# A change to a kernel

A Trainium2 kernel in Tile. Each change is traced through the code before it is run; then its result is given, and at the end why.

## The inputs

From the reference program:

~~~python
D_MODEL = 1024
BATCH = 1
SEQ = 256
DEPTH = 2
GRID_W = 64
CTX_LEN = 256
N_MIXERS = 2
N_HEADS = 16
HEAD_DIM = D_MODEL // N_HEADS
NA_KH = 8
NA_KW = 16
NA_QCB = NA_KW
NA_KCB = 2 * NA_KW
WA_KV_HEADS = 4
WA_GROUPS = N_HEADS // WA_KV_HEADS
WA_WINDOW = 128
WA_BLOCK = 128
D_FF = 2816
FFN_RES = 0.5
ROPE_BASE = 10000.0
N_MOD = 9
ALPHA = (2 * DEPTH) ** 0.25
BETA = (8 * DEPTH) ** -0.25
LN_EPS = 1e-5
NEG_INF = -1e30
N_NA_LAYERS = (DEPTH + 1) // 2
N_WA_LAYERS = DEPTH // 2
SGU_HEADS = 4
SGU_HEAD_DIM = 64
SGU_W = SGU_HEADS * SGU_HEAD_DIM
CHUNK = 128
FNET_GROUPS = 4
FNET_GROUP_DIM = 64
FNET_W = FNET_GROUPS * FNET_GROUP_DIM
MLA_HEADS = 4
QK_NOPE_DIM = 128
QK_ROPE_DIM = 64
QK_DIM = QK_NOPE_DIM + QK_ROPE_DIM
V_DIM = 128
Q_LORA = 256
KV_LORA = 128
MLA_W = MLA_HEADS * V_DIM
Q_BLOCK = 128
ROPE_THETA = 10000.0
OFF_U = 0
OFF_V = OFF_U + SGU_W
OFF_F = OFF_V + SGU_W
OFF_Q = OFF_F + FNET_W
OFF_KV = OFF_Q + Q_LORA
OFF_KR = OFF_KV + KV_LORA
N_EXPERTS = 16
EPS = 1e-6
def setup_inputs(seed=0):
    out = dict(first_inputs(seed))
    for name, value in second_inputs(seed + 1).items():
        if name != "x":
            out[name + "_2"] = value
    return out
def setup_inputs(seed=0):
    import zlib
    import numpy as np
    out = dict(_drawn_inputs(seed))
    spreads = {}
    factors = {'ctx': 3.528,
     'b_mod': 7.356,
     'na_rpb': 8.0,
     'wa_sinks': 8.0,
     'ctx_2': 3.392,
     'b_ada_2': 4.233,
     'sgu_norm_2': 8.0,
     'b_sgu_2': 8.0,
     'q_lora_norm_2': 8.0,
     'kv_lora_norm_2': 8.0,
     'q_norm_2': 8.0,
     'k_norm_2': 8.0}
    for name, (base, spread) in spreads.items():
        noise = np.random.default_rng([zlib.crc32(name.encode()), seed]).standard_normal(out[name].shape)
        drawn = base * np.exp(spread * noise) if base else spread * noise
        out[name] = __import__('jax').numpy.asarray(drawn.astype(out[name].dtype))
    for name, factor in factors.items():
        out[name] = (out[name] * factor).astype(out[name].dtype)
    return out
~~~

## The kernel

This version passes the check below. Parts that the changes do not touch are left out, as marked.

~~~python
from contextlib import ExitStack
import numpy as np
import concourse.bacc as bacc
import concourse.bass as bass
import concourse.tile as tile
from concourse import mybir
from concourse.bass_utils import run_bass_kernel_spmd
F32 = mybir.dt.float32
F32R = mybir.dt.float32r
AF = mybir.ActivationFunctionType
ALU = mybir.AluOpType
AX = mybir.AxisListType.X
P = 128
D = 1024
KT = D // P
NT = 512
HALF = 256
FT = 22
FH = FT // 2
ALPHA = 4.0 ** 0.25
LN_EPS = 1e-5
RMS_EPS = 1e-6
NEG = -1e30
LOWEST = -3e38
QK_SCALE = 192.0 ** -0.5
BLK1 = [(0, l, c) for l in range(2) for c in range(9)]
BLK2 = [(1, l, c) for l in range(2) for c in range(6)]
CHUNKS = BLK1 + BLK2
CI = {c: i for i, c in enumerate(CHUNKS)}
PE_CHUNKS = [(0, 0, 0), (0, 0, 1)]
DV_CHUNKS = [c for c in CHUNKS if c not in PE_CHUNKS]
EARLY = 3
RING = 6, 7, 0, 1, 2, 3, 4, 5
FILLS = [(56, 72), (64, 32)]
def chunk_variants(ch):
    b, l, c = ch
    if l == 1 and ((b == 0 and c > 4) or (b == 1 and c > 1)):
        return (0,)
    return (0, 1)
def is_gate(ch):
    b, l, c = ch
    return c % 3 == 2
def constants():
# ... lines 44 to 52 left out
    out["ropeT"] = np.stack(
        [np.tile(cos64.T, (2, 1)), np.tile(sin64.T, (2, 1))], 1
# ... lines 55 to 80 left out
    out["iota"] = np.tile(np.arange(32, dtype=f), (P, 1))
# ... lines 82 to 87 left out
def lay_out(a):
    c = np.ascontiguousarray
    def kmajor(w):
        k = w.shape[-2] // P
        w = w.reshape(*w.shape[:-2], k, P, w.shape[-1])
        return np.swapaxes(w, -3, -2)
    def halves(w):
        w = kmajor(w)
        w = w.reshape(*w.shape[:-1], 2, 512)
        return c(np.moveaxis(w, -2, -4))
# ... lines 98 to 145 left out
    o["waqk"] = c(wqk.transpose(2, 1, 3, 0, 4)).reshape(5, P, 2 * KT * P)
    o["wav"] = c(kmajor(w[:, D + 256 :]))
    wo = a["wa_w_o"][0].reshape(16, 64, D)[order].reshape(D, D)
    o["wao"] = halves(wo)
# ... lines 150 to 177 left out
def build(nc, tc, a, out, es, probe=None, stop=None):
    V, S, G, T = nc.vector, nc.scalar, nc.gpsimd, nc.tensor
    uid = [0]
    def nm(s):
        uid[0] += 1
        return f"{s}_{uid[0]}"
    def pool(name, stack=es, space=None, side="left"):
        kw = {"space": space} if space else {"reuse_waits": "tile", "side": side}
        return stack.enter_context(tc.tile_pool(name=name, bufs=1, **kw))
    cst = pool("cst")
    per = pool("per")
    dn, fb = [None], [None]
    ps = pool("ps", space=bass.MemoryType.PSUM)
# ... lines 191 to 193 left out
    def set_banks(**kw):
        roles.clear()
        roles.update(kw)
    def bank(role):
        ids = roles[role]
        i = turn[role] = (turn.get(role, -1) + 1) % len(ids)
        return ps.tile([P, 512], F32, tag=f"p{ids[i]}", name=nm("p" + role))
    FFN_BANKS = dict(B=(0, 1, 2, 3), A=(4, 5, 6, 7), U0=(4, 5), U1=(6, 7), U2=(0, 1), G=(4, 5), U=(6, 7))
    ATT_BANKS = dict(
        L=(0, 1, 2, 3), B=(0, 1), R=(0, 1), T=(2, 3), A=(4, 5, 6, 7), S=(4, 5, 6), O=(7,),
        U0=(4, 5), U1=(6, 7),
    )
    MIX_BANKS = dict(U0=(4, 5, 6, 7), U1=(4, 5, 6, 7), A=(0, 1, 2, 3), B=(4, 5, 6, 7), H=(4, 5), T=(6, 7), S=(0, 1, 2, 3), O=(4, 5), R=(4, 5), L=(6, 7))
    EXP_BANKS = dict(
        A=(4, 5, 6, 7), B=(0, 1, 2, 3), R=(4, 5, 0, 1), X0=(2, 3), X1=(0, 1),
    )
    set_banks(**FFN_BANKS)
    def const(name, where=None):
        t = (where or cst).tile(list(a[name].shape), F32, name=nm(name))
        nc.sync.dma_start(t, a[name])
        return t
    def mm3(o, lh, ll, rh, rl, start, stop):
        T.matmul(o, lh, rh, start=start, stop=False)
        T.matmul(o, lh, rl, start=False, stop=False)
        T.matmul(o, ll, rh, start=False, stop=stop)
    last_dve = [None]
    ident = const("ident")
    x = [per.tile([P, D], F32, tag=f"x{t}", bufs=1, name=f"x{t}") for t in range(4)]
    mc = cst.tile([P, len(CHUNKS), 2, KT], F32, name="mc")
    def row():
        return dn[0].tile([P, D], F32, tag="raw", bufs=6, name=nm("raw"))
    def raw(src, shape):
        t = row()
        n = int(np.prod(shape))
        v = t[:, :n]
        if len(shape) == 2:
            v = v.rearrange("p (a b) -> p a b", b=shape[1])
        nc.sync.dma_start(v, src)
        return v
    def first_operand():
        new_u()
        uh, ul = uh_ul
        sc = cst.tile([P, 2, KT], F32, tag="affs", bufs=2, name=nm("affs"))
        tags = ["modw", "modw", "modw", "lnr0", "lnr1"]
        bufs = {"modw": 3, "lnr0": 1, "lnr1": 1}
        def modulation(j):
            b = bank("G")[:, :HALF]
            for hf in range(2):
                tag = tags[(2 * j + hf) % 5]
                w = fb[0].tile([P, 4, HALF], F32, tag=tag, bufs=bufs[tag], name=nm("wm"))
# ... lines 244 to 254 left out
            sb = dn[0].tile([P, 512], F32, tag="rt", bufs=2, name=nm("pes"))[:, :HALF]
# ... lines 256 to 265 left out
        def operand(j):
# ... lines 267 to 269 left out
            u32 = dn[0].tile([P, 2, HALF], F32, tag="u32", bufs=2, name=nm("u32"))
# ... lines 271 to 289 left out
    class Dense:
        def __init__(self, stack):
            weights, rest = pool(nm("dw"), stack), pool(nm("dn"), stack)
            self.of = dict.fromkeys(["raw"] + [f"w{i}" for i in range(4)], weights)
            self.rest = rest
        def tile(self, shape, dtype, tag, **kw):
            return self.of.get(tag, self.rest).tile(shape, dtype, tag=tag, **kw)
    def dense(stack):
        dn[0] = Dense(stack)
# ... lines 299 to 304 left out
    silc = fb[0].tile([P, KT, 32], F32, name="silc")
    V.memset(silc, 0.0)
    S.activation(silc[:, :, 0:2], ccol[:, :, 0:2], AF.Silu)
    halfneg = cst.tile([P, 8], F32, name="halfneg")
    last_dve[0] = V.memset(halfneg, -0.5)
    lncol = const("lncol", fb[0])
    zeros = fb[0].tile([P, HALF], F32, name="zeros")
    V.memset(zeros, 0.0)
    cb = {}
    def cond_rows(b):
        for v in range(2):
            t = fb[0].tile([P, D], F32, tag=f"cb{v}", name=nm("cb"))
            nc.scalar.dma_start(t, a["crow"][2 * b + v].partition_broadcast(P))
            S.activation(t, t, AF.Silu)
            cb[(b, v)] = t
    def filler():
        done_rows = set()
        for ch in DV_CHUNKS:
# ... lines 323 to 327 left out
            for j in range(KT):
                w = fb[0].tile([P, D], F32, tag="modw", bufs=3, name=nm("modw"))
                nc.sync.dma_start(w, src[:, j])
                with tc.issue_after(last_dve[0].ins):
                    for v in chunk_variants(ch):
                        junk = fb[0].tile([P, D], mybir.dt.bfloat16, tag="junk", name=nm("junk"))
# ... lines 334 to 347 left out
    def fill(n=1):
        for _ in range(n):
            ch = next(fill_it, None)
            if ch is None:
                if fill_at[0] is not None:
                    fill_done.add(fill_at[0])
                return False
            if fill_at[0] not in (None, ch):
                fill_done.add(fill_at[0])
            fill_at[0] = ch
        return True
    class Pace:
        def __init__(self, total, steps):
            self.total, self.steps, self.at, self.n = total, steps, 0, 0
        def __call__(self, w):
            self.at += w
            while self.n < self.total and self.n * self.steps < self.total * self.at:
                self.n += 1
                fill()
    def need(ch):
        if ch in PE_CHUNKS:
            return
        while ch not in fill_done:
            if not fill():
                break
    def mcol(ch, v, k):
        return mc[:, CI[ch], v, k : k + 1]
    def gate_scratch(ch, nv, role="B"):
        need(ch)
        n = nv * KT
        tb = bank(role)
        T.transpose(tb[:n, :P], mc[:, CI[ch], :nv].rearrange("p v k -> p (v k)"), ident)
        sb = per.tile([2 * KT, P], F32, tag="grs", bufs=1, name=nm("grs"))
        V.tensor_copy(sb[:n], tb[:n, :P])
        scr = dr.tile([nv, KT, P], F32, name=nm("gscr"))
        G.dma_start(scr.rearrange("v a b -> (v a) b"), sb[:n])
        return scr
    def gate_rows(ch, nv, scr=None):
        scr = gate_scratch(ch, nv) if scr is None else scr
        gates = {}
        for v in range(nv):
            gates[v] = per.tile([P, D], F32, tag=f"gate{v}", name=nm("gate"))
            row = scr[v : v + 1].rearrange("o a b -> o (a b)")
            G.dma_start(gates[v], row.to_broadcast([P, D]))
        return gates
    def split(src, on=V):
# ... lines 394 to 396 left out
        w = dn[0].tile([P, 2, 1024], F32R, tag=f"w{i}", bufs=1, name=nm("w"))
# ... lines 398 to 407 left out
    def new_u(n=NT):
        uh_ul[0] = dn[0].tile([P, KT, n], F32R, tag="uh", name=nm("uh"))
        uh_ul[1] = dn[0].tile([P, KT, n], F32R, tag="ul", name=nm("ul"))
    def to_u(src, v, sc, sh, uh, ul, role=None, c0=None):
        c0 = v * HALF if c0 is None else c0
        c1 = c0 + HALF
        for kk in range(KT // 2):
# ... lines 415 to 423 left out
            u32 = dn[0].tile([P, 2, HALF], F32, tag="u32", bufs=2, name=nm("u32"))
            for k2 in range(2):
# ... lines 426 to 428 left out
                )
            ks = slice(2 * kk, 2 * kk + 2)
            V.tensor_copy(uh[:, ks, c0:c1], u32)
            V.tensor_tensor(
                ul[:, ks, c0:c1], u32, uh[:, ks, c0:c1].bitcast(F32), ALU.subtract
            )
    def ffn_affine(b, l, c_sh, ln=None):
        sc = cst.tile([P, 2, KT], F32, tag="affs", bufs=2, name=nm("affs"))
        sh = cst.tile([P, 2, KT], F32, tag="affh", bufs=2, name=nm("affh"))
# ... lines 438 to 446 left out
        return (lambda v, k: sc[:, v, k : k + 1]), (lambda v, k: sh[:, v, k : k + 1])
    def project(units, lhs, toks, evac, tag="A", tail=1, each=None, between=None):
        units = list(units)
        banks = {}
        toks = list(toks)
        if tail == 4 and len(toks) == 2:
            tail = 2
        step = len(toks) // 2 if tail > 1 else 2
        pairs = [toks[i : i + step] for i in range(0, len(toks), step)]
        n_head = max(0, len(units) - tail)
        def run(i, w, ks, ts):
            wh, wl = w
            n = wh.shape[-1]
            for t in ts:
                if i == 0:
                    banks[t] = bank(tag)
                for kk, k in enumerate(ks):
                    lh, ll = lhs(k, t)
                    mm3(
                        banks[t][:, :n],
                        lh,
                        ll,
                        wh[:, kk],
                        wl[:, kk],
                        start=(i == 0 and kk == 0),
                        stop=(i == len(units) - 1 and kk == len(ks) - 1),
                    )
                if i == len(units) - 1:
                    evac(t, banks[t][:, :n])
        for i in range(n_head):
            w, ks = units[i]()
            run(i, w, ks, toks)
            if each:
                each()
        last = [units[i]() for i in range(n_head, len(units))]
        for j, ts in enumerate(pairs):
            if between:
                between(j)
            for i, (w, ks) in enumerate(last):
                run(n_head + i, w, ks, ts)
    def wunits(src, nk, per_split):
        n = int(src.shape[-1])
        def unit(s0, s1):
            return lambda: (split(raw(src[:, s0:s1], (s1 - s0, n))), range(s0, s1))
        return [unit(s0, min(nk, s0 + per_split)) for s0 in range(0, nk, per_split)]
    def residual(gates, coef, alpha, dh, add=G):
        def evac(t, y):
            sl = slice(dh * 512, dh * 512 + 512)
            tmp = dn[0].tile([P, 512], F32, tag="rt", bufs=2, name=nm("rt"))
            V.scalar_tensor_tensor(tmp, y, coef, gates[t // 2][:, sl], ALU.mult, ALU.mult)
            if alpha is None:
                add.tensor_tensor(x[t][:, sl], x[t][:, sl], tmp, ALU.add)
            else:
                V.scalar_tensor_tensor(
                    x[t][:, sl], x[t][:, sl], alpha, tmp, ALU.mult, ALU.add
                )
        return evac
    def ln_tile(t, st):
        mv = per.tile([P, 2], F32, tag="mv", bufs=4, name=nm("mv"))
        V.bn_aggr(mv, st)
        V.tensor_scalar(mv[:, 1:2], mv[:, 1:2], LN_EPS, None, ALU.add)
        root = G.tensor_tensor(mv[:, 1:2], mv[:, 1:2], halfneg[:, 0:1], ALU.pow)
        V.tensor_scalar(x[t], x[t], mv[:, 0:1], mv[:, 1:2], ALU.subtract, ALU.mult)
        return root
    def stats(t, dh, st):
        V.bn_stats(st[:, dh], x[t][:, dh * 512 : dh * 512 + 512])
    def ln_rows(ln):
        r = []
        for j in range(2):
            t = fb[0].tile([P, D], F32, tag=f"lnr{j}", name=nm("lnr"))
            G.dma_start(t, a["lnrow"][ln, j].partition_broadcast(P))
            r.append(t)
        return r
    def ln_finish(t, rows, eng=G):
        eng.tensor_tensor(x[t], x[t], rows[0], ALU.mult)
        eng.tensor_tensor(x[t], x[t], rows[1], ALU.add)
# ... lines 523 to 526 left out
        def part(v):
            roots = [ln_tile(t, sts[t]) for t in (2 * v, 2 * v + 1)]
            to_u(x, v, sc, sh, uh, ul)
            return roots[-1]
        last = part(0)
        def rest():
            with tc.issue_after((part(1) if len(toks) > 2 else last).ins):
                for t in toks:
                    ln_finish(t, rows)
        return rest
    def ffn(l, j, toks, rest, fills, beside=None):
# ... lines 538 to 542 left out
        with ExitStack() as st:
            gp = pool(nm("gp"), st)
            sts = {t: per.tile([P, 2, 6], F32, tag="st", bufs=8, name=nm("st")) for t in toks}
            c_sh = 0 if j == 0 else 6
            gates = None
            for fh in range(2):
# ... lines 549 to 551 left out
                def part(f, w, o, cols):
                    for k in range(KT):
                        mm3(
                            o[:, cols],
                            w[0][:, k],
                            w[1][:, k],
                            uh[:, k, cols],
                            ul[:, k, cols],
                            start=k == 0,
                            stop=k == KT - 1,
                        )
                def finish(f):
                    pa, pv = accs.pop(f)
                    sa = gp.tile([P, NT], F32, tag="sa", bufs=2, name=nm("sa"))
                    S.activation(sa[:, :n], pa[:, :n], AF.Silu)
                    V.tensor_tensor(sa[:, :n], sa[:, :n], pv[:, :n], ALU.mult)
                    gh = gp.tile([P, NT], F32R, tag="gh", bufs=FH, name=nm("gh"))
                    gl = gp.tile([P, NT], F32R, tag="gl", bufs=FH, name=nm("gl"))
                    S.activation(gh[:, :n], sa[:, :n], AF.Copy)
                    V.tensor_tensor(gl[:, :n], sa[:, :n], gh[:, :n].bitcast(F32), ALU.subtract)
                    gts[f % FH] = (gh, gl)
                def weights(f, on=V):
                    return [
                        split(raw(a["ffin"][fi, f, :, i * D : (i + 1) * D], (KT, P)), on)
                        for i in range(2)
                    ]
# ... lines 578 to 597 left out
                elif fh == 0:
                    lead = []
                    for f in fs[:2]:
                        ws = weights(f)
                        accs[f] = (bank("B"), bank("B"))
                        for i in range(2):
                            part(f, ws[i], accs[f][i], slice(0, HALF))
                        lead.append((f, ws))
                    rest()
                    for f, ws in lead:
                        if nv == 2:
                            for i in range(2):
                                part(f, ws[i], accs[f][i], slice(HALF, NT))
                        finish(f)
                    fs = fs[2:]
# ... lines 613 to 621 left out
                for dh in range(2):
                    if fh and dh and beside:
                        beside()
                    res = residual(gates, 0.5, ALPHA if fh == 0 else None, dh)
                    def evac(t, y):
                        res(t, y)
                        if fh == 1:
                            stats(t, dh, sts[t])
                    project(
                        wunits(a["ffout"][fi, fh, dh], FH, 2),
                        lambda k, t: tuple(g[:, t * P : t * P + P] for g in gts[k]),
                        toks,
                        evac,
                        tail=4 if fh and dh else 1,
                        each=lambda: pace(1),
# ... lines 637 to 649 left out
    def __init__(self, d):
        self.__dict__.update(d)
def first_block(env):
    e = Env(env)
    nc, a, V, S, G, T, nm, bank, per = e.nc, e.a, e.V, e.S, e.G, e.T, e.nm, e.bank, e.per
# ... lines 655 to 674 left out
    for j in range(2):
        rows.append(e.row())
        nc.scalar.dma_start(rows[j], a["lnrow"][5, j].partition_broadcast(P))
    for t in range(2):
        mv = e.per.tile([P, 2], F32, tag="mv", bufs=4, name=nm("mv"))
# ... lines 680 to 684 left out
def second_context(e):
    for t in (2, 3):
        e.nc.scalar.dma_start(e.x[t], e.a["ctx2"][(t - 2) * P : (t - 1) * P])
    sc, sh = e.ffn_affine(1, 0, 0)
    e.to_u({t: normed(e, e.row(), t) for t in (2, 3)}, 1, sc, sh, *e.uh_ul, role="U2")
    e.mix_affine[0] = sc, sh
def softmax_rows(e, pool, rows, sinks=None, scale=1.0):
    V, S, nm, per = e.V, e.S, e.nm, e.per
    n = len(rows)
    st = per.tile([P, 5, n], F32, tag="sm", bufs=6, name=nm("sm"))
    outs = []
    for i, (s, bias) in enumerate(rows):
        w = int(s.shape[-1])
        p = pool.tile(
# ... lines 699 to 712 left out
        else:
            V.tensor_reduce(m, s, AX, ALU.max)
        outs.append(p)
    V.tensor_scalar(st[:, 1], st[:, 0], -scale, None, ALU.mult)
    for i, ((s, bias), p) in enumerate(zip(rows, outs)):
        S.activation(p, s if bias is None else p, AF.Exp, bias=st[:, 1, i : i + 1],
                     scale=scale, accum_out=st[:, 3, i : i + 1])
# ... lines 720 to 728 left out
def transpose_probs(e, pt, outs, nkb):
    V, S, T = e.V, e.S, e.T
    for qt, p in enumerate(outs):
        b = e.bank("T").rearrange("p (a b) -> p a b", a=4)
        for kb in range(nkb):
            T.transpose(b[:, kb], p[:, kb * P : kb * P + P], e.ident)
        cp = V.tensor_copy if qt == 0 else S.copy
        cp(pt[:, :, qt * P : qt * P + P], b[:, :nkb])
ROWS = [slice(0, 64), slice(64, 128)]
def head_parts(e, pool, src, tag, scale, keys, bufs=1):
    V, S, nm = e.V, e.S, e.nm
    n = int(src.shape[-1])
    def tile(i):
        return pool.tile([P, n], F32R, tag=f"{tag}{i}", bufs=bufs, name=nm("hp"))
    hi = [tile(j) for j in range(2)]
    lo = tile(2) if keys else None
    for j in range(2):
        r, o = ROWS[j], ROWS[1 - j]
        S.activation(hi[j][r], src[r], AF.Copy, scale=scale)
        h = hi[j][r].bitcast(F32)
        if keys:
            V.tensor_copy(hi[j][o], hi[j][r])
            V.tensor_tensor(lo[r], src[r], h, ALU.subtract)
        else:
            V.scalar_tensor_tensor(hi[j][o], src[r], scale, h, ALU.mult, ALU.subtract)
    return hi, lo
def attend_rows(e, pool, q, k, bias, sinks, with_ctx):
    T = e.T
    kh, kl = k
    def dot(b, j, qc, kc):
        r = ROWS[j]
        T.matmul(b, q[j][:, qc], kh[j][:, kc], start=True, stop=False)
        T.matmul(b, q[j][r, qc], kl[r, kc], start=False, stop=True)
    lat, sk = [], []
    for j in range(2):
        for qt in range(2):
            b = e.bank("S")
            dot(b, j, slice(qt * P, qt * P + P), slice(0, NT))
            lat.append((b, bias(j, qt)))
            sk.append(sinks(j) if sinks else None)
    jobs = [(softmax_rows(e, pool, lat, sk if sinks else None), 0, 4)]
    if with_ctx:
        ctx = []
        for j in range(2):
            b = e.bank("S").rearrange("p (a b) -> p a b", a=2)
            for qt in range(2):
                c0 = HALF + qt * P
                dot(b[:, qt], j, slice(c0, c0 + P), slice(HALF, NT))
                ctx.append((b[:, qt], None))
        jobs.append((softmax_rows(e, pool, ctx), 2, 2))
    return jobs
def attend_values(e, jobs, v, vcol, o):
    T = e.T
    rs = ROWS
    for outs, k0, nkb in jobs:
        pts = []
        for j in range(2):
            pt = e.fb[0].tile([P, 4, HALF], F32, tag="modw", bufs=3, name=e.nm("pt"))
            transpose_probs(e, pt[:, :nkb], outs[2 * j : 2 * j + 2], nkb)
            pts.append(pt)
        c = slice(0, HALF) if k0 == 0 else slice(HALF, NT)
        for kb in range(nkb):
            for j in range(2):
                T.matmul(
                    o[rs[j], c], v[k0 + kb][:, vcol(j)], pts[j][:, kb],
                    start=kb == 0, stop=kb == nkb - 1, tile_position=(0, 64 * j),
                )
def head_outputs(e, pool, n):
    oh, ol = e.uh_ul
    kept = pool.tile([P, KT - 1, n], F32, name=e.nm("kept"))
    def split(k, o):
        e.S.activation(oh[:, k, :n], o, AF.Copy)
        e.V.tensor_tensor(ol[:, k, :n], o, oh[:, k, :n].bitcast(F32), ALU.subtract)
    def take(k, o):
        if k >= KT - 1:
            split(k, o)
            return
        e.V.tensor_copy(kept[:, k], o)
        if k == KT - 2:
            for i in range(KT - 1):
                split(i, kept[:, i])
    return take
def neighborhood(e, rest):
    nc, a, V, S, G, T, nm, per = e.nc, e.a, e.V, e.S, e.G, e.T, e.nm, e.per
    uh, ul = e.uh_ul
    with ExitStack() as st:
        pool = e.pool(nm("na"), st)
        take = head_outputs(e, pool, NT)
        def lhs(k, t):
            return uh[:, k, t * P : t * P + P], ul[:, k, t * P : t * P + P]
        def values(dh):
            v = [pool.tile([P, 512], F32, tag=f"v{t}", name=nm("v")) for t in range(4)]
            e.project(
                e.wunits(a["nav"][dh], KT, 2), lhs, range(4),
                lambda t, y: S.copy(v[t], y),
            )
            return v
        vals, qks, rows = {}, {}, {}
        def qk_weights(hp):
            return [
                e.split(e.raw(a["naqk"][hp, :, i * D : (i + 1) * D], (KT, P)))
                for i in range(2)
            ]
        def products(b, w, c):
            for k in range(KT):
                e.mm3(b[:, c], w[0][:, k], w[1][:, k], uh[:, k, c], ul[:, k, c],
                      k == 0, k == KT - 1)
        def close_qk(hp, bs):
            q = head_parts(e, pool, bs[0], "q", 0.125, False)[0]
            qks[hp] = q, head_parts(e, pool, bs[1], "k", 1.0, True)
        def project_qk(hp):
            ws = qk_weights(hp)
            bs = [e.bank("B") for _ in range(2)]
            for i in range(2):
                products(bs[i], ws[i], slice(0, NT))
            close_qk(hp, bs)
        def score(hp):
            bt = e.fb[0].tile([P, 2, 2, HALF], F32, tag=f"lnr{hp % 2}", name=nm("nab"))
            for rq in range(4):
                nc.scalar.dma_start(
                    bt[64 * (rq % 2) : 64 * (rq % 2) + 64, rq // 2],
                    a["nabias"][:, 2 * hp : 2 * hp + 2, 3 - rq : 7 - rq],
                )
            q, k = qks.pop(hp)
            rows[hp] = attend_rows(e, pool, q, k, lambda j, qt: bt[:, qt, j], None, True)
        def finish(hp):
            o = e.bank("O")
            attend_values(
                e, rows.pop(hp), vals[hp // 4],
                lambda j: slice((2 * (hp % 4) + j) * 64, (2 * (hp % 4) + j) * 64 + 64), o,
            )
            take(hp, o)
        lead = []
        for hp in range(2):
            ws = qk_weights(hp)
            bs = [e.bank("L") for _ in range(2)]
            for i in range(2):
                products(bs[i], ws[i], slice(0, HALF))
            lead.append((ws, bs))
        rest()
        for hp, (ws, bs) in enumerate(lead):
            for i in range(2):
                products(bs[i], ws[i], slice(HALF, NT))
            if hp == 0:
                close_qk(0, bs)
        vals[0] = values(0)
        score(0)
        for hp in range(KT):
            if hp == 0:
                close_qk(1, lead[1][1])
            elif hp + 1 < KT:
                project_qk(hp + 1)
            if hp == 4:
                vals[1] = values(1)
            finish(hp)
            if hp + 1 < KT:
                score(hp + 1)
    return close_attention(e, 0, a["nao"], uh, ul, range(4))
def close_attention(e, l, wo, oh, ol, toks):
    gates = e.gate_rows((0, l, 5), len(toks) // 2)
    sts = {t: e.per.tile([P, 2, 6], F32, tag="st", bufs=8, name=e.nm("st")) for t in toks}
    def lhs(k, t):
        return oh[:, k, t * P : t * P + P], ol[:, k, t * P : t * P + P]
    for dh in range(2):
        res = e.residual(gates, 1.0, ALPHA, dh)
        def evac(t, y):
            res(t, y)
            e.stats(t, dh, sts[t])
        e.project(e.wunits(wo[dh], KT, 2), lhs, toks, evac, tail=4 if dh else 1)
    return sts
def window(e, rest):
    nc, a, V, S, G, T, nm, per = e.nc, e.a, e.V, e.S, e.G, e.T, e.nm, e.per
    uh, ul = e.uh_ul
    with ExitStack() as st:
        pool = e.pool(nm("wa"), st)
        v = [pool.tile([P, HALF], F32, name=nm("v")) for _ in range(4)]
        take = head_outputs(e, pool, HALF)
        rope = pool.tile([P, 2, HALF], F32, name=nm("rope"))
        nc.scalar.dma_start(rope, a["ropeT"])
        rot = pool.tile([P, P], F32, name=nm("rot"))
        nc.scalar.dma_start(rot, a["rot"])
        mask = pool.tile([P, 2, HALF], F32, name=nm("mask"))
        nc.scalar.dma_start(mask, a["wamask"])
        sink = pool.tile([P, 16], F32, name=nm("sink"))
        nc.scalar.dma_start(sink, a["sinks"][0].partition_broadcast(P))
        def lhs(k, t):
            return uh[:, k, t * P : t * P + P], ul[:, k, t * P : t * P + P]
        def evac(t, y):
            S.copy(v[t], y)
        def roped(b, n):
            t = e.dn[0].tile([P, NT], F32, tag="rt", bufs=2, name=nm("roped"))[:, :n]
            S.copy(t, b[:, :n])
            rb = e.bank("R")
            T.matmul(rb[:, :HALF], rot, t[:, :HALF], start=True, stop=True)
            tmp = pool.tile([P, HALF], F32, tag="rtmp", bufs=2, name=nm("rtmp"))
            V.tensor_tensor(tmp, rb[:, :HALF], rope[:, 1], ALU.mult)
            V.tensor_tensor(t[:, :HALF], t[:, :HALF], rope[:, 0], ALU.mult)
            V.tensor_tensor(t[:, :HALF], t[:, :HALF], tmp, ALU.add)
            return t
        ks, qs, rows = [], {}, {}
        def tile_weights(m):
            return e.split(e.raw(a["waqk"][m // 2, :, (m % 2) * D : (m % 2 + 1) * D], (KT, P)))
        def products(b, w, c):
            for k in range(KT):
                e.mm3(b[:, c], w[0][:, k], w[1][:, k], uh[:, k, c], ul[:, k, c],
                      k == 0, k == KT - 1)
        def project_tile(m):
            w = tile_weights(m)
            b = e.bank("B")
            products(b, w, slice(0, HALF))
            qs[m - 2] = head_parts(e, pool, roped(b, HALF), "q", 0.125, False, 2)[0]
        def score(i):
            rows[i] = attend_rows(
                e, pool, qs.pop(i), ks[i // 4], lambda j, qt: mask[:, qt],
                lambda j: sink[:, 2 * i + j : 2 * i + j + 1], False,
            )
        def finish(i):
            o = e.bank("O")
            attend_values(
                e, rows.pop(i), v,
                lambda j: slice((2 * (i // 4) + j) * 64, (2 * (i // 4) + j) * 64 + 64), o,
            )
            take(i, o[:, :HALF])
        lead = []
        for m in range(4):
            lead.append((tile_weights(m), e.bank("L")))
            products(lead[m][1], lead[m][0], slice(0, HALF))
        rest()
        for m in range(2):
            w, b = lead[m]
            products(b, w, slice(HALF, NT))
            ks.append(head_parts(e, pool, roped(b, NT), f"k{m}", 1.0, True))
        for m in range(2):
            qs[m] = head_parts(e, pool, roped(lead[2 + m][1], HALF), "q", 0.125, False, 2)[0]
        e.project(e.wunits(a["wav"], KT, 4), lhs, range(4), evac)
        score(0)
        for i in range(KT):
            if i + 2 < KT:
                project_tile(i + 4)
            if i + 1 < KT:
                score(i + 1)
            finish(i)
    return close_attention(e, 1, a["wao"], uh, ul, range(2))
def rms_scale(e, src, n, dst=None, junk=None):
    V, S, G, nm, per = e.V, e.S, e.G, e.nm, e.per
    r = per.tile([P, 1], F32, tag="rms", bufs=8, name=nm("rms")) if dst is None else dst
    S.activation(junk, src, AF.Square, accum_out=r)
    V.tensor_scalar(r, r, 1.0 / n, RMS_EPS, ALU.mult, ALU.add)
    G.tensor_tensor(r, r, e.halfneg[:, 0:1], ALU.pow)
    return r
def second_block(env):
    e = Env(env)
    nc, a, V, S, G, T, nm, per = e.nc, e.a, e.V, e.S, e.G, e.T, e.nm, e.per
    x = e.x
    e.nprob = {512: 4, 256: 4}
    for l in range(2):
        with ExitStack() as es:
            early = e.pool(nm("early"), es, side="right") if l else None
            e.nprob[256] = 2 + 2 * (1 - l)
            with ExitStack() if l else e.dense_first as ds:
                if l:
                    e.dense(ds)
                scr, started = mixers(e, l, early)
            experts(e, l, early, scr, started)
        if e.stop in (f"e{l}", f"ec{l}"):
            break
def local(e, pool, name):
    t = pool.tile(list(e.a[name].shape), F32, name=e.nm(name))
    e.nc.scalar.dma_start(t, e.a[name])
    return t
def normed(e, xh, t):
    r = rms_scale(e, e.x[t], D, junk=xh)
    e.V.tensor_scalar(xh, e.x[t], r, None, ALU.mult)
    return xh
def rope_rows(e, pool, z, tt):
    V, nm = e.V, e.nm
    zv = z.rearrange("p h (a b c) -> p h a b c", a=2, b=2)
    tmp = e.dn[0].tile([P, 4, 4, 32], F32, tag="u32", bufs=2, name=nm("rope"))
    tv = tmp.rearrange("p w h (a c) -> p w h a c", a=2)
    for pa in range(2):
        cs = [
            e.ropeM[:, tt, i, pa][:, None, :].to_broadcast([P, 4, 16]) for i in range(2)
        ]
        x1, x2 = zv[:, :, pa, 0], zv[:, :, pa, 1]
        V.tensor_tensor(tv[:, 0, :, pa], x1, cs[0], ALU.mult)
        V.tensor_tensor(tv[:, 1, :, pa], x2, cs[1], ALU.mult)
        V.tensor_tensor(tv[:, 2, :, pa], x1, cs[1], ALU.mult)
        V.tensor_tensor(tv[:, 3, :, pa], x2, cs[0], ALU.mult)
    V.tensor_tensor(zv[:, :, :, 0], tv[:, 0], tv[:, 1], ALU.subtract)
    V.tensor_tensor(zv[:, :, :, 1], tv[:, 2], tv[:, 3], ALU.add)
def mixers(e, l, early):
    nc, a, V, S, G, T, nm, per = e.nc, e.a, e.V, e.S, e.G, e.T, e.nm, e.per
    x = e.x
    e.set_banks(**e.MIX_BANKS)
    full = range(4) if l == 0 else range(2)
    nv = len(full) // 2
    with ExitStack() as st:
        pool = e.pool(nm("mx"), st, side="right")
        e.dftn = local(e, pool, "dftn")
        e.dftd = local(e, pool, "dftd")
        e.ropeM = local(e, pool, "ropeM")
        if l == 0:
            sc, sh = e.mix_affine[0]
            us = [[u[:, :, v * HALF : v * HALF + HALF] for u in e.uh_ul] for v in range(2)]
        else:
            sc, sh = e.ffn_affine(1, l, 0)
            e.new_u(HALF)
            both = early.tile([P, 2, KT, HALF], F32R, tag="big", bufs=EARLY, name=nm("uc"))
            us = [e.uh_ul, [both[:, 0], both[:, 1]]]
        def rows_of(v, place):
            with e.tc.high_priority():
                return {t: normed(e, place(t), t) for t in (2 * v, 2 * v + 1)}
        def operand(v):
            xh = rows_of(v, lambda t: e.row()) if l else first_rows
            with e.tc.high_priority():
                e.to_u(xh, v, sc, sh, *us[v], c0=0)
        if l == 0:
            first_rows = rows_of(
                0, lambda t: per.tile([P, D], F32, tag=f"gate{t}", name=nm("row"))
            )
        norm = pool.tile([P, 256], F32, name=nm("sgun"))
        nc.scalar.dma_start(norm, a["sgun"][l].partition_broadcast(P))
        qkn = pool.tile([P, 2, 192], F32, name=nm("qkn"))
        nc.scalar.dma_start(qkn, a["qkn"][l].partition_broadcast(P))
        wsgu = pool.tile([P, 4, P], F32, name=nm("wsgu"))
        nc.scalar.dma_start(wsgu, a["wsgu"][l])
        bsgu = pool.tile([P, 4], F32, name=nm("bsgu"))
        nc.scalar.dma_start(bsgu, a["bsgu"][:, l])
        qlora = pool.tile([P, 2], F32, name=nm("qlora"))
        nc.scalar.dma_start(qlora, a["qlora"][:, l])
        kvlora = pool.tile([P, 1], F32, name=nm("kvlora"))
        nc.scalar.dma_start(kvlora, a["kvlora"][:, l : l + 1])
        def lhs(k, t):
            c = slice(t % 2 * P, t % 2 * P + P)
            return tuple(u[:, k, c] for u in us[t // 2])
        gel, fr = {}, {}
        def evac_a(t, y):
            g = pool.tile([P, 512], F32, tag="prob512", bufs=e.nprob[512], name=nm("gel"))
            S.activation(g, y, AF.Gelu_apprx_tanh)
            gel[t] = g
        def evac_b(t, y):
            f = pool.tile([P, 256], F32, tag="prob256", bufs=e.nprob[256], name=nm("fr"))
            V.tensor_copy(f, y)
            fr[t] = f
        cq = pool.tile([P, 2, nv * HALF], F32, name=nm("cq"))
        ckv = pool.tile([P, NT], F32, name=nm("ckv"))
        krs, kss = {}, {}
        def evac_c(t, y):
            w = e.dn[0].tile([P, 512], F32, tag="rt", bufs=2, name=nm("cw"))[:, :448]
            kr = pool.tile([P, 64], F32, tag="kr", bufs=4, name=nm("kr"))
            ks = pool.tile([P, 1], F32, tag="ks", bufs=4, name=nm("ks"))
            S.activation(w[:, 384:], y[:, 384:], AF.Square, accum_out=ks)
            V.tensor_copy(kr, y[:, 384:])
            krs[t], kss[t] = kr, ks
            parts = [(256, 384, 128, 2)]
            if t in full:
                parts = [(0, 256, 256, 0)] + parts
            b = e.bank("T")
            for c0, c1, n, slot in parts:
                r = rms_scale(e, y[:, c0:c1], n, junk=w[:, c0:c1])
                V.tensor_scalar(w[:, c0:c1], y[:, c0:c1], r, None, ALU.mult)
                for i in range((c1 - c0) // P):
                    T.transpose(
                        b[:, (slot + i) * P : (slot + i + 1) * P],
                        w[:, c0 + i * P : c0 + (i + 1) * P], e.ident,
                    )
            tok = slice(t * P, t * P + P)
            if t in full:
                for i in range(2):
                    V.tensor_scalar(
                        cq[:, i, tok], b[:, i * P : i * P + P], qlora[:, i : i + 1],
                        None, ALU.mult,
                    )
            V.tensor_scalar(ckv[:, tok], b[:, 256:384], kvlora, None, ALU.mult)
        order = [2, 3, 0, 1]
        held = []
        def between(j):
            if l or j:
                operand(1 - j)
            if j:
                for t, y in held:
                    evac_c(t, y)
        e.project(
            e.wunits(a["winc"][l], KT, 2), lhs, order,
            lambda t, y: evac_c(t, y) if t < 2 else held.append((t, y)), tail=4, between=between,
        )
        wuq = [e.raw(a["wuq"][l, :, k], (768,)) for k in range(2)]
        wukv = e.raw(a["wukv"][l], (D,))
        cat = []
        def to_cat(k, cols, src):
            w = int(src.shape[-1])
            S.activation(cat[0][:, k, cols], src, AF.Copy)
            V.tensor_tensor(
                cat[1][:, k, cols], src, cat[0][:, k, cols].bitcast(F32), ALU.subtract
            )
        qT = pool.tile([P, 6, nv * HALF], F32, name=nm("qT"))
        kT = pool.tile([P, 6, NT], F32, name=nm("kT"))
        vals, spare = {}, [None]
        def heads(t, nope, ropes, rope_ss, gain, dstT, rope_src):
            nv4 = nope.rearrange("p (h d) -> p h d", h=4)
            z = pool.tile([P, 768], F32, tag="z", bufs=2, name=nm("z"))
            zn = z[:, :512].rearrange("p (h d) -> p h d", h=4)
            zr = z[:, 512:].rearrange("p (h d) -> p h d", h=4)
            ss = per.tile([P, 2, 4], F32, tag="ss", bufs=4, name=nm("ss"))
            S.activation(z[:, :512], nope, AF.Square)
            V.tensor_reduce(ss[:, 0], zn, AX, ALU.add)
            if rope_src is None:
                S.activation(z[:, 512:], ropes, AF.Square)
                V.tensor_reduce(ss[:, 1], zr, AX, ALU.add)
                V.tensor_tensor(ss[:, 0], ss[:, 0], ss[:, 1], ALU.add)
            else:
                V.tensor_scalar(ss[:, 0], ss[:, 0], rope_ss, None, ALU.add)
            V.tensor_scalar(ss[:, 0], ss[:, 0], 1.0 / 192, RMS_EPS, ALU.mult, ALU.add)
            G.tensor_tensor(ss[:, 0], ss[:, 0], e.halfneg[:, 0:4], ALU.pow)
            for h in range(4):
                V.scalar_tensor_tensor(
                    zn[:, h], nv4[:, h], ss[:, 0, h : h + 1], qkn[:, gain, :P],
                    ALU.mult, ALU.mult,
                )
                rs = rope_src if rope_src is not None else ropes[:, h * 64 : h * 64 + 64]
                V.scalar_tensor_tensor(
                    zr[:, h], rs, ss[:, 0, h : h + 1], qkn[:, gain, P:],
                    ALU.mult, ALU.mult,
                )
            if t < 2:
                rope_rows(e, pool, zr, t)
            for g in range(2):
                b = e.bank("T")
                for i in range(3):
                    s = 3 * g + i
                    T.transpose(b[:, i * P : i * P + P], z[:, s * P : s * P + P], e.ident)
                S.copy(
                    dstT[:, 3 * g : 3 * g + 3, t * P : t * P + P],
                    b[:, :384].rearrange("p (i c) -> p i c", i=3),
                )
        def head_tile(t):
            tok = slice(t * P, t * P + P)
            kn, kvv = e.bank("H"), e.bank("H")
            T.matmul(kn, ckv[:, tok], wukv[:, :512], start=True, stop=True)
            T.matmul(kvv, ckv[:, tok], wukv[:, 512:], start=True, stop=True)
            if l == 0:
                vt = pool.tile([P, 512], F32, tag="vt", bufs=4, name=nm("vt"))
            else:
                if t % 2 == 0:
                    spare[0] = per.tile([P, D], F32, tag=f"x{2 + t // 2}", bufs=1, name=nm("vt"))
# ... lines 1174 to 1186 left out
        def sgu(t):
            g = gel[t]
            vn = e.dn[0].tile([P, 256], F32, tag="u32", bufs=2, name=nm("vn"))
# ... lines 1190 to 1192 left out
            for h in range(4):
                T.matmul(
                    zb[:, h * 64 : h * 64 + 64], wsgu[:, h], vn[:, h * 64 : h * 64 + 64],
                    start=True, stop=True,
                )
            for h in range(4):
# ... lines 1199 to 1207 left out
        def dft(v, m):
# ... lines 1209 to 1215 left out
            ab = e.dn[0].tile([P, 2, 256], F32, tag="u32", bufs=2, name=nm("ab"))
# ... lines 1217 to 1222 left out
        def score(h, v):
            rp, rr = 4 + h // 2, slice(64 * (h % 2), 64 * (h % 2) + 64)
            keys = slice(0, NT) if v == 0 else slice(HALF, NT)
            nk = 512 if v == 0 else 256
            sc = []
            for qt in range(2):
                tok = slice((2 * v + qt) * P, (2 * v + qt + 1) * P)
                b = e.bank("S")
                T.matmul(b[:, :nk], qT[:, h, tok], kT[:, h, keys], start=True, stop=False)
                T.matmul(b[:, :nk], qT[rr, rp, tok], kT[rr, rp, keys], start=False, stop=True)
                sc.append((b[:, :nk], None))
            rows[(h, v)] = softmax_rows(e, pool, sc, scale=QK_SCALE)
        def values(h, v):
            nkb = 4 - 2 * v
            where, tag = (per, f"gate{h % 2}") if l else (pool, "pt")
            pt = where.tile([P, D], F32, tag=tag, bufs=2 - l, name=nm("pt"))
# ... lines 1239 to 1249 left out
        mine = [t for t in order if t in full]
        e.project(e.wunits(a["wina"][l], KT, 2), lhs, mine, evac_a)
        e.project(e.wunits(a["winb"][l], KT, 4), lhs, mine, evac_b)
        cat.extend(e.uh_ul)
        for t in mine:
# ... lines 1255 to 1268 left out
        def lhs2(k, t):
            return tuple(c[:, k, t * P : t * P + P] for c in cat)
        for dh in range(2):
            e.project(
                e.wunits(a["wout"][l, dh], KT, 2), lhs2, full,
                e.residual(gates, 1.0, None, dh, V), tail=2,
            )
            if dh == 0:
                route_half(
                    e, started[0], *started[3:], 0,
                    lambda v, kk: e.dn[0].tile([P, 2, HALF], F32, tag="u32", bufs=2, name=nm("u")),
                )
    return later, started
def experts(e, l, early, scr, started):
# ... lines 1283 to 1287 left out
    with ExitStack() as st:
        slots = [e.pool(nm("big"), st) for _ in range(6 if l else 8)]
# ... lines 1290 to 1293 left out
        def room(kind, i, shape, dtype):
            p = px if kind == "xs" else pool
            return p.tile([P] + shape, dtype, tag=f"{kind}{i}", bufs=1, name=nm(kind))
        gcol = [pool.tile([P, 4], F32, name=nm("gcol")) for _ in range(nv)]
        def big(src, cuts=1):
            where = ring[turn[0] % len(ring)]
            turn[0] += 1
            t = where.tile([P, 4096], F32, tag="big", bufs=ring.count(where), name=nm("big"))
            n = 4096 // cuts
            for i in range(cuts):
                nc.sync.dma_start(t[:, i * n : i * n + n], src[:, i * n : i * n + n])
            return t
        def gate_up(g, before=None):
# ... lines 1307 to 1331 left out
        for g in range(4):
# ... lines 1333 to 1335 left out
            for v in range(nv):
                hd = pool.tile([P, 512], F32, tag="row", bufs=rows, name=nm("hd"))
# ... lines 1338 to 1342 left out
                h = pool.tile([P, 4, P], F32, tag=f"hT{v}", bufs=1, name=nm("hT"))
                V.tensor_copy(h.rearrange("p a b -> p (a b)"), b)
                hT.append(h)
            for dh in range(2):
                py = [e.bank("B") for _ in range(nv)]
# ... lines 1348 to 1361 left out
                for v in reversed(range(nv)):
                    gc = gcol[v][:, g : g + 1]
                    yh = pool.tile([P, 512], F32R, tag="row", bufs=rows, name=nm("yh"))
                    yl = pool.tile([P, 512], F32R, tag="row", bufs=rows, name=nm("yl"))
# ... lines 1366 to 1369 left out
                    for tt in range(2):
                        b = e.bank("B")
                        lt = selT[v][:, g, tt * P : tt * P + P]
                        T.matmul(b, lt, yh, start=True, stop=False)
                        T.matmul(b, lt, yl, start=False, stop=True)
                        t = 2 * v + tt
                        tmp = pool.tile([P, 512], F32, tag="row", bufs=rows, name=nm("tmp"))
# ... lines 1377 to 1380 left out
def route_start(e, l, nv, pool):
    a, V, T, nm = e.a, e.V, e.T, e.nm
    sc, sh = e.ffn_affine(1, l, 3)
    z = pool.tile([P, 768], F32, tag="z", bufs=2, name=nm("wrt"))
# ... lines 1385 to 1389 left out
    base = e.per.tile([P, 2, 16], F32, tag="base", bufs=1, name=nm("base"))
    shift = e.mc[:, CI[(1, l, 3)]]
    for v in range(nv):
        prod = e.dn[0].tile([P, 2, HALF], F32, tag="u32", bufs=2, name=nm("prod"))
# ... lines 1394 to 1399 left out
    flat = base.rearrange("p v c -> p (v c)")[:, : 16 * nv]
    T.matmul(bb[:, : 16 * nv], ones, flat, start=True, stop=True)
    V.tensor_copy(flat, bb[:, : 16 * nv])
    return sc, sh, base, [e.bank("L") for _ in range(nv)], wrt, scaled
# ... lines 1404 to 1430 left out
def choose(e, p2, l, nv, room, xs, selT, gcol, started):
# ... lines 1432 to 1436 left out
    ones = p2.tile([P, P], F32, name=nm("ones"))
# ... lines 1438 to 1444 left out
    rms = p2.tile([P, nv, 2], F32, name=nm("rms"))
# ... lines 1446 to 1453 left out
    logit = p2.tile([P, nv, 2, 16], F32, name=nm("logit"))
# ... lines 1455 to 1466 left out
    mx = p2.tile([P, 3, nv, 2], F32, name=nm("mx"))
# ... lines 1468 to 1472 left out
    aff = p2.tile([P, 2, 2, 16], F32, name=nm("aff"))
# ... lines 1474 to 1486 left out
    top = p2.tile([32, 8], F32, name=nm("top"))
# ... lines 1488 to 1496 left out
    mask = p2.tile([P, 2, 32], F32, name=nm("mask"))
# ... lines 1498 to 1500 left out
    for tt in range(2):
        o = pb[:, tt * 32 : tt * 32 + 32]
        if tt:
            T.matmul(o, ones, mask[:, 0], start=True, stop=False)
        T.matmul(o, upper, mask[:, tt], start=tt == 0, stop=True)
    pos = p2.tile([P, 2, 32], F32, name=nm("pos"))
    pf = pos.rearrange("p t c -> p (t c)")
    V.tensor_scalar(pf, flat, -1000.0, 1000.0, ALU.mult, ALU.add)
    V.tensor_tensor(pf, pf, pb[:, :64], ALU.add)
    def exact(kp, later=None):
        for v in range(nv):
            p = parts[(v, kp)] = room("xs", 4 * v + kp, [2, 4, P], F32R)
            for tt in range(2):
                r = rms[:, v, tt : tt + 1]
                xt = x[2 * v + tt][:, kp * HALF : kp * HALF + HALF]
                xt = xt.rearrange("p (a b) -> p a b", a=2)
                hi, lo = p[:, :, 2 * tt], p[:, :, 2 * tt + 1]
                S.activation(hi, xt, AF.Copy, scale=r)
                with e.tc.issue_after(later) if later else ExitStack():
                    V.scalar_tensor_tensor(lo, xt, r, hi.bitcast(F32), ALU.mult, ALU.subtract)
    exact(0)
    for v in range(nv):
        for tt in range(2):
            s = p2.tile([P, 16, 32], F32R, tag="sel", bufs=2 * nv, name=nm("sel"))
# ... lines 1525 to 1529 left out
    def gather(v, kp):
        bs = []
        for k2 in range(2):
            b = e.bank(f"X{v}")
            for i in range(4):
                T.matmul(
                    b, parts[(v, kp)][:, k2, i], sel[(v, i // 2)], start=i == 0, stop=i == 3,
                )
            bs.append(b)
        dst = xs[(v, kp)] = room("xs", 4 * v + kp, [2, 512], F32)
        for k2, b in enumerate(bs):
# ... lines 1541 to 1547 left out
    def back(v):
        selT[v] = room("selT", v, [4, 256], F32R)
        for g in range(4):
# ... lines 1551 to 1558 left out
            gt = p2.tile([P, 16], F32, tag="gt", bufs=2, name=nm("gt"))
            V.tensor_tensor(gt, gb[:, :16], own[:, g], ALU.mult)
            V.tensor_reduce(gcol[v][:, g : g + 1], gt, AX, ALU.add)
    def finish():
        for v in range(nv):
            back(v)
    return gather, finish
def kernel(**inputs):
    a = lay_out({k: np.asarray(v) for k, v in inputs.items()})
    nc = bacc.Bacc("TRN2", target_bir_lowering=False, num_devices=1)
    aps = {
        k: nc.dram_tensor("in_" + k, v.shape, F32, kind="ExternalInput").ap()
        for k, v in a.items()
    }
    out = nc.dram_tensor("out", (256, D), F32, kind="ExternalOutput").ap()
# ... lines 1574 to 1579 left out
~~~

## The check

Each version is built for the chip and then run in the instruction-level simulator with its race detector on. The run must end, and the outputs must be finite and agree with the reference within bounds. A version can fail by a data race, a semaphore race, a deadlock, NaN or inf, wrong values, a read of memory that it has not written, or a refusal by the build. The simulator fills memory that was never written with NaN and refuses most reads of bytes that still belong to an earlier tile. Tile gives a tile its slot at its first write; tiles of one tag take their slots in the order in which the code first writes them, while other ready work may be reordered; a deadlock over slots is found when the kernel is built. The race detector takes semaphore waits and drains, with what follows from them, as order. Queue order serves between TensorE's matmuls and transposes, except in the row-tile case below; on another engine it does not order a compute instruction's write after an earlier compute instruction's read, whatever the distance. It also counts as data races, when nothing orders them, two engines on one PSUM bank and 32-partition quadrant, reads included; two matmuls from different row tiles of one tiling mode into one bank and quadrant; and two Pool instructions in which different Q7 cores both read or both write the same 16 partitions, the cores being counted from each operand's start partition. A wait on an engine's compute instruction covers its earlier compute instructions. Most reads of SBUF or PSUM bytes last written under another tensor's name are refused, padding included.

## Change 1, to the kernel above

~~~diff
--- before.py
+++ after.py
@@ -949,18 +949,19 @@
                 lambda j: slice((2 * (i // 4) + j) * 64, (2 * (i // 4) + j) * 64 + 64), o,
             )
             take(i, o[:, :HALF])
-        lead = []
-        for m in range(4):
-            lead.append((tile_weights(m), e.bank("L")))
+        lead = {}
+        for m in (2, 3, 0, 1):
+            lead[m] = tile_weights(m), e.bank("L")
             products(lead[m][1], lead[m][0], slice(0, HALF))
         rest()
         for m in range(2):
             w, b = lead[m]
             products(b, w, slice(HALF, NT))
-            ks.append(head_parts(e, pool, roped(b, NT), f"k{m}", 1.0, True))
+        e.project(e.wunits(a["wav"], KT, 4), lhs, range(4), evac)
+        for m in range(2):
+            ks.append(head_parts(e, pool, roped(lead[m][1], NT), f"k{m}", 1.0, True))
         for m in range(2):
             qs[m] = head_parts(e, pool, roped(lead[2 + m][1], HALF), "q", 0.125, False, 2)[0]
-        e.project(e.wunits(a["wav"], KT, 4), lhs, range(4), evac)
         score(0)
         for i in range(KT):
             if i + 2 < KT:
~~~

### Trace

1. The diff, in order.
- Lead loop: `lead` becomes a dict filled in the order 2, 3, 0, 1. This permutes the `w0`..`w3` buffers and the four `L` banks (tags `p0`..`p3`) among the values of m.
- Projection: the `wav` projection (role `A`, `p4`..`p7`, output `v[0..3]`) moves ahead of all rope work.
- Key ropes: `roped` and `head_parts` for `k0` and `k1` leave the second-half product loop and get their own loop, using `rt` (2 slots), role `R` = `p0`/`p1`, and `rtmp`.

2. Names and shapes. Keys 0..3 all exist before `lead[m]` and `lead[2 + m]` are read. `ks` still receives m=0 and then m=1, and `qs` still gets 0 and 1. `products` for m=0 and 1 cover columns 0:256 before `rest()` and 256:512 after it; m=2 and 3 cover 0:256 only. Shapes and values are unchanged.

3. Do the weights collide? `split` is partly left out, but its tag is `w{i}` with one buffer each, over four tags. Assuming rotation, m=2,3,0,1 take wa,wb,wc,wd. `wunits(a["wav"], KT, 4)` makes two units of 4*256 = 1024 columns, taking wa and wb. The matmuls of m=2 and 3 on those ended before `rest()`, while wc and wd are last read by the second-half products, already written in the code. No cycle arises here.

4. Does the `wav` projection collide in PSUM? It uses four `A` banks, `p4`..`p7`, each evacuated by `S.copy(v[t], y)`. None of the waiting leads is there. `v` is written before the first `attend_values`. Both halves of `uh` are complete after `rest()`. This closes.

5. Accumulation bits. The second-half group in the m=0 bank starts with start=True while the first-half group is already closed. By the Trainium skill's PSUM page, start clears bits and not data, so the first 256 columns survive. The `wav` groups use other banks.

6. Which bank holds which lead when `roped` asks for role `R`? `roped(b)` does `S.copy(t, b[:, :n])` into an `rt` slot, then writes `rb` on `p0` or `p1`. The `t` slot stays held until `head_parts` has read it, which needs `rb`. With two `rt` slots, the ropes of m=0 and 1 hold both. The copy that frees lead 2's bank is the third user of `rt`, and lead 3's is the fourth. So neither `R` bank wanted by the m=0 and m=1 ropes may hold lead 2 or lead 3.

7. Apply this to the earlier order for each possible `L` start s.
- s=0: m0..3 on p0,p1,p2,p3. Each key rope's `rb` lands on the bank its own copy has just freed.
- s=1: m3 sits on p0, which is blocked.
- s=2: m2, m3 sit on p0, p1, which is blocked.
- s=3: m1 on p0, m2 on p1. The first `rb` could wait for lead 1's copy, but the second `rb` on p1 waits for lead 2, which needs the `rt` slot of rope 0; that one can finish, so this is possible.

8. The printed `L` calls before `window` are four in `neighborhood`, which would suggest s=0 if `turn` is never reset. That count lets the passing version build, but the setup of `turn` and parts of `first_block` are left out; a start of 0 (or 3) is what the earlier version needs.

9. Apply the new order.
- s=0: m2 on p0, m3 on p1, m0 on p2, m1 on p3. Rope 0 copies p2 to `rt` slot 0 and wants `rb` on `p0` or `p1`; lead 2 or lead 3 is still there.
- Lead 2 is freed only by the third `rt` tile, which waits for one of the two slots; slot 0 is read by the `rb` matmul itself and then by `head_parts`. Reordering cannot help, since tiles of tag `rt` are first written in code order. Rope 1 is stuck likewise. This is a closed cycle.
- s=3: m2 on p3, m3 on p0, m0 on p1, m1 on p2. The `p0` request of one of the first two ropes waits for lead 3, whose copy is the fourth `rt` tile and needs a slot after the third has one. With `R` starting at p0, rope 0 waits for it, and slot 0 never frees.

10. Remaining places. `project_tile` takes `B` banks after all leads are read. `score(0)` uses `S` banks after the `A` evacuations. `rtmp` keeps its order. No new operand type or engine appears, and space is unchanged.

11. Weighing. The only fault found is the slot cycle between `rt` and `p0`/`p1`. It holds for each `L` start that lets the earlier version build. The doubt is the unseen state of `turn`: a true start of 2 would place m0 and m1 on `p0`/`p1` and let this version run. The forecast is a deadlock over slots found at build time.

Verdict before the run: it deadlocks (chance of passing: 35 in 100).

### Result

The version deadlocked.

~~~text
DeadlockException: Deadlock detected!
Tile affs_2857_15900 (needed by I-15902, InstTensorScalarPtr from kernel.py::440) is waiting for a slot of tag 'affs' of pool 'cst' (bufs=2); all of that tag's slots are held by affs_2235_12462, affs_2564_14453.
Tile affh_2858_15901 (needed by I-15903, InstTensorCopy from kernel.py::442) is waiting for a slot of tag 'affh' of pool 'cst' (bufs=2); all of that tag's slots are held by affh_2236_12463, affh_2565_14454.
Tile w_2135_11927 (needed by I-11928, InstActivation from kernel.py::402) is waiting for a slot of tag 'w2' of pool 'dw_2' (bufs=1); all of that tag's slots are held by w_2039_11443.
Tile roped_2019_11372 (needed by I-11373, InstTensorCopy from kernel.py::920) is waiting for a slot of tag 'rt' of pool 'dn_3' (bufs=2); all of that tag's slots are held by roped_2007_11338, roped_2013_11355.
Tile w_2159_12048 (needed by I-12049, InstActivation from kernel.py::402) is waiting for a slot of tag 'w3' of pool 'dw_2' (bufs=1); all of that tag's slots are held by w_2063_11564.
Tile w_2212_12308 (needed by I-12309, InstActivation from kernel.py::402) is waiting for a slot of tag 'w0' of pool 'dw_2' (bufs=1); all of that tag's slots are held by w_2087_11685.
Tile pR_2008_11340 (needed by I-11341, InstMatmult from kernel.py::922) is waiting for a slot of tag 'p0' of pool 'ps' (bufs=1); all of that tag's slots are held by pL_1979_11003.
Tile pR_2014_11357 (needed by I-11358, InstMatmult from kernel.py::922) is waiting for a slot of tag 'p1' of pool 'ps' (bufs=1); all of that tag's slots are held by pL_1982_11033.
Tile w_2216_12327 (needed by I-12328, InstActivation from kernel.py::402) is waiting for a slot of tag 'w1' of pool 'dw_2' (bufs=1); all of that tag's slots are held by w_2111_11806.
[cut]
~~~

## Trying a fix

Step 9 found this fault, with s=0: pR_2008 and pR_2014 wait for p0 and p1, held by leads pL_1979 and pL_1982; roped_2019 cannot copy lead 2 while roped_2007 and roped_2013 hold `rt`. Banks picked by m restore the rope pairing and keep the new order.

~~~diff
--- before.py
+++ after.py
@@ -950,7 +950,7 @@
             )
             take(i, o[:, :HALF])
-        lead = {}
+        lead, banks = {}, [e.bank("L") for _ in range(4)]
         for m in (2, 3, 0, 1):
-            lead[m] = tile_weights(m), e.bank("L")
+            lead[m] = tile_weights(m), banks[m]
             products(lead[m][1], lead[m][0], slice(0, HALF))
         rest()
~~~

Leads 0 and 1 now sit on p0 and p1, so each key rope copies its lead out of the very bank that its `rb` requests, and the query ropes follow as the `rt` slots free. Products still run in the order 2, 3, 0, 1 and `wav` stays ahead of the ropes on p4 to p7. No space is added. The remaining risk is another fault hidden behind this deadlock, such as in the moved projection; none shows in the printed code. Chance of passing: 91 in 100.

The patched version passed the check.

The run confirms that binding the leads' banks to m ends the deadlock and that nothing hidden behind it fails the check; the patched version was not run on a chip. The patch cures the fault by changing only which bank each lead holds. Processing order 2, 3, 0, 1 and the early `wav` projection stay; only the changed bank pairing is given up. Writing the query ropes first is another place to mend.

## Why change 1 failed

The rule comes from the check: tiles of one tag are first written in code order, so a query rope cannot take an `rt` slot ahead of the key ropes. A rope whose own slot is still held must not need a bank that only a later user of that slot can empty. In the original kernel the key leads took their `L` banks first, so each key rope's own copy freed the bank its `R` tile took.

On a chip. The build stops while the instructions are being ordered, so no program exists and nothing reaches a chip.

The trace in hindsight. The forecast was right. Step 9 decided it, in its case s=0: the message shows the first two leads on `p0` and `p1`. This settles the doubt of steps 8 and 11 over the left-out state of `turn`: the start was 0, so the start of 2 that step 11 feared did not occur. Step 3 rested on an assumed rotation of the weight tags.

Step 6 is too strong where it says "neither `R` bank wanted by the m=0 and m=1 ropes may hold lead 2 or lead 3". The second rope's bank may hold lead 2, because the first rope can finish and free a slot, as step 7 itself finds for s=3.

To carry over. When a change reorders tiles that fill rotating PSUM banks, recheck that the consumers drain them in an order that frees each bank the consumers themselves request, within the slots of their scratch tag.
